# A change to a kernel

A Trainium2 kernel in raw Bass. Each change is traced through the code before it is run; then its result is given, and at the end why.

## The inputs

From the reference program:

~~~python
D_MODEL = 1024
BATCH = 1
SEQ = 1024
DEPTH = 1
MEM_LEN = 256
EXPAND = 2
D_MIX = EXPAND * D_MODEL
GLA_HEADS = 4
GLA_HEAD_K = 128
GLA_HEAD_V = 256
GLA_KEY_WIDTH = GLA_HEADS * GLA_HEAD_K
GLA_VAL_WIDTH = GLA_HEADS * GLA_HEAD_V
GLA_LOWRANK = 16
GLA_GATE_TAU = 16.0
HGRN_HEADS = 4
HGRN_HEAD_DIM = 128
HGRN_WIDTH = HGRN_HEADS * HGRN_HEAD_DIM
LB_FLOOR = 1e-30
XATTN_HEADS = 4
XATTN_HEAD_DIM = 128
XATTN_WIDTH = XATTN_HEADS * XATTN_HEAD_DIM
SPLIT_SIZES = (GLA_KEY_WIDTH, GLA_KEY_WIDTH, GLA_VAL_WIDTH, GLA_LOWRANK,
               HGRN_WIDTH, HGRN_WIDTH, HGRN_WIDTH,
               XATTN_WIDTH,
               D_MIX)
D_IN_PROJ = 6160
CHUNK = 16
NORM_EPS = 1e-6
PLE_DIM = 256
CHUNK_2 = 128
A_GROUPS = 8
A_GROUP_DIM = D_MODEL // A_GROUPS
A_WIDTH = A_GROUPS * A_GROUP_DIM
B_HEADS = 8
B_QK_DIM = 64
B_V_DIM = 2 * B_QK_DIM
B_QK_WIDTH = B_HEADS * 2 * B_QK_DIM
B_WIDTH = B_HEADS * B_V_DIM
Q_BLOCK = 128
ROPE_THETA = 10000.0
LN_EPS = 1e-5
RMS_EPS = 1e-5
def setup_inputs(seed=0):
    out = dict(first_inputs(seed))
    for name, value in second_inputs(seed + 1).items():
        if name != "x":
            out[name + "_2"] = value
    return out
def setup_inputs(seed=0):
    import zlib
    import numpy as np
    out = dict(_drawn_inputs(seed))
    spreads = {}
    factors = {'gla_b_gate': 3.449,
     'a_ln_g_2': 35.718,
     'a_ln_b_2': 64.0,
     'a_b_s_2': 8.0,
     'b_lam_q1_2': 3.693,
     'b_lam_k1_2': 8.0,
     'b_lam_q2_2': 64.0,
     'b_lam_k2_2': 64.0,
     'b_subln_g_2': 8.0}
    for name, (base, spread) in spreads.items():
        noise = np.random.default_rng([zlib.crc32(name.encode()), seed]).standard_normal(out[name].shape)
        drawn = base * np.exp(spread * noise) if base else spread * noise
        out[name] = __import__('jax').numpy.asarray(drawn.astype(out[name].dtype))
    for name, factor in factors.items():
        out[name] = (out[name] * factor).astype(out[name].dtype)
    return out
~~~

## The kernel

This version passes the check below. Parts that the changes do not touch are left out, as marked.

~~~python
from contextlib import ExitStack
import concourse.bass as bass
import concourse.mybir as mybir
import numpy as np
F32 = mybir.dt.float32
F32R = mybir.dt.float32r
I32 = mybir.dt.int32
ACT = mybir.ActivationFunctionType
ALU = mybir.AluOpType
AX = mybir.AxisListType
P = 128
TOK = 1024
D = 1024
KT = D // P
NT = TOK // P
HALF = 512
# ... lines 17 to 36 left out
B_HEADS = 8
# ... lines 38 to 51 left out
def build(nc, I, out):
# ... lines 53 to 67 left out
    with ctx:
# ... lines 69 to 129 left out
        with ExitStack() as own:
            X = sb("X", [P, NT, D], F32, own)
            with ExitStack() as part:
# ... lines 133 to 135 left out
                with ExitStack() as gone:
                    wple_lo = sb("wple_lo", [P, 2, D], F32R, gone)
                wple = sb("wple", [P, 2, D], F32, part)
                wple_hi = sb("wple_hi", [P, 2, HALF], F32R, part)
# ... lines 140 to 150 left out
            with ExitStack() as part:
                peg = sb("ple_gate", [P, 2, HALF], F32, part)
                mpb = sb("merge_b", [P, 2, HALF], F32, part)
                pT_hi, pT_lo = [sb(f"ple_{n}", [P, 2, 2, P], F32R, part) for n in ("hi", "lo")]
# ... lines 155 to 202 left out
        ps_fill = [ps_a[:, 0, :], ps_a[:, 1, :], ps_b[:, 0, :], ps_b[:, 1, :]]
# ... lines 204 to 280 left out
        def load_pair(sp, pair, whole=False):
# ... lines 282 to 307 left out
        def gemm_part(pe, s, it, b, i, part, filled=None):
# ... lines 309 to 315 left out
            if s.form == "F":
                f, h = i // 2, i % 2
                for k in range(part * KT // PARTS, (part + 1) * KT // PARTS):
                    wh, wl = [x[b][:, k, f * P:(f + 1) * P] for x in (w_hi, w_lo)]
                    ah, al = [x[:, k, h * HALF:(h + 1) * HALF] for x in (at_hi, at_lo)]
                    wait_filled(k, h)
                    nc.tensor.matmul(ps_gemm[i % 2], wh, ah, start=(k == 0), stop=False)
                    nc.tensor.matmul(ps_gemm[i % 2], wh, al, start=False, stop=False)
                    last = nc.tensor.matmul(ps_gemm[i % 2], wl, ah, start=False, stop=(k == KT - 1))
            else:
                for n in range(part * 2 * KT // PARTS, (part + 1) * 2 * KT // PARTS):
# ... lines 327 to 329 left out
                    wh, wl = [x[b][:, k, :] for x in (w_hi, w_lo)]
                    ah, al = [x[:, k, t * P:(t + 1) * P] for x in (at_hi, at_lo)]
                    wait_filled(k, t // CH)
                    nc.tensor.matmul(o, ah, wh, start=(k == 0), stop=False)
                    nc.tensor.matmul(o, ah, wl, start=False, stop=False)
                    last = nc.tensor.matmul(o, al, wh, start=False, stop=(k == KT - 1))
            if part == PARTS - 1:
                last.then_inc(tile_done, 1)
        def whole_tile(pe, s, it, b, i, filled=None):
# ... lines 339 to 391 left out
        def pair_tile(bank, h, k, n):
            o = bank.rearrange("p (b n) -> p b n", b=2)
            tok = slice((CH * h + n) * P, (CH * h + n + 1) * P)
            ah, al, wh, wl = at_hi[:, k, tok], at_lo[:, k, tok], w_hi2[:, :, k, :], w_lo2[:, :, k, :]
            nc.tensor.matmul(o, ah, wh, start=(k == 0), stop=False)
            nc.tensor.matmul(o, ah, wl, start=False, stop=False)
            return nc.tensor.matmul(o, al, wh, start=False, stop=(k == KT - 1))
# ... lines 399 to 414 left out
        def entry_pass(pe, g, banks, free, filled):
            for b in range(2):
                pe.wait_ge(w_split, g + b + 3)
                for n in range(CH):
# ... lines 419 to 422 left out
                    for k in range(KT):
                        if b == 0 and n == 0:
                            pe.wait_ge(fill_lo, filled + k + 1)
                        wh, wl, ah, al = w_hi[b][:, k, :], w_lo[b][:, k, :], at_hi[:, k, tok], at_lo[:, k, tok]
                        nc.tensor.matmul(o, ah, wh, start=(k == 0), stop=False)
                        nc.tensor.matmul(o, ah, wl, start=False, stop=False)
                        last = nc.tensor.matmul(o, al, wh, start=False, stop=(k == KT - 1))
# ... lines 430 to 554 left out
        def p0_act(act):
# ... lines 556 to 563 left out
            for n in range(2 * KT):
                act.wait_ge(fill_tp, n + 1)
                nc.scalar.activation(at_hi[:, n % KT, n // KT * HALF:(n // KT + 1) * HALF], ps_fill[n % 4], ACT.Copy,
# ... lines 567 to 587 left out
        def input_low(dve, n):
            k, h = n % KT, n // KT
            dve.wait_ge(fill_hi, n + 1)
            nc.vector.scalar_tensor_tensor(
                at_lo[:, k, half(h)], ps_fill[n % 4], cols[:, NORM + k:NORM + k + 1],
                at_hi[:, k, half(h)].bitcast(F32), ALU.mult, ALU.subtract).then_inc(fill_lo, 1)
# ... lines 594 to 598 left out
        def p0_dve(dve):
# ... lines 600 to 602 left out
            for k in range(KT):
                dve.wait_ge(mem_tp, k + 1)
                nc.vector.tensor_scalar(mem_t[:, k, :], ps_fill[k % 4][:, 0:MEM], cols[:, MEMN + k:MEMN + k + 1], None,
# ... lines 606 to 650 left out
        def p0_pe(pe):
            pe.wait_ge(consts_in, 48)
            pe.wait_ge(scaled, MT)
            for k in range(KT):
                if k >= 4:
                    pe.wait_ge(mem_ev, k - 3)
                for t in range(MT):
                    last = nc.tensor.transpose(ps_fill[k % 4][:, t * P:(t + 1) * P],
# ... lines 659 to 669 left out
        def fill_transposes(pe, x, n0, ready, before, halves_=range(2)):
            for n in range(halves_[0] * KT, (halves_[-1] + 1) * KT):
                fill_transpose(pe, x, n0, ready, before, n)
        def fill_transpose(pe, x, n0, ready, before, n):
# ... lines 674 to 678 left out
            for j in range(CH):
                last = nc.tensor.transpose(ps_fill[n % 4][:, j * P:(j + 1) * P],
# ... lines 681 to 904 left out
        def half(h):
            return slice(h * HALF, (h + 1) * HALF)
        def load_gates(sp, head, h):
            sp.dma_start(rb[:, half(h)], logg[bass.ds(row_of(sp, head), P), half(h)]).then_inc(r_in_b[h], 16)
        def load_qk(sp, row, mixer, h):
            for to, of in ((rq, mixer.q), (rk, mixer.k)):
                sp.dma_start(to[:, half(h)], of[bass.ds(row, P), half(h)]).then_inc(r_in_qk[h], 16)
        def load_values(sp, head, mixer, h):
            w = mixer.nv * P
            col = head * w + mixer.at if isinstance(head, int) else sp.snap(head * w + mixer.at)
            sp.dma_start(rv[:, CH * h:CH * (h + 1), 0:w], tok1[half(h), bass.ds(col, w)].rearrange("(t p) n -> p t n", p=P)
# ... lines 916 to 919 left out
        def load_gate(sp, head, mixer, h):
            rows = mixed(sp, head, mixer)
            sp.dma_start(rgt[:, h, 0:mixer.nv, :], feat1[GATE:GATE + 2 * D, half(h)][rows, :].rearrange("(v p) n -> p v n", p=P)
# ... lines 923 to 937 left out
        def store_mixed(sp, head, mixer, h):
            rows = mixed(sp, head, mixer)
            sp.dma_start(mixT[:, half(h)][rows, :].rearrange("(v p) n -> p v n", p=P), rmx[:, 0:mixer.nv, :]).then_inc(r_st, 16)
# ... lines 941 to 1306 left out
        def rest_load(sp, n):
# ... lines 1308 to 1310 left out
            sp.dma_start(rest_slots[slot], mixT[rows:rows + 2 * P, half(h)].rearrange("(a p) n -> p a n", p=P)
                         ).then_inc(part_in[slot], 16)
        def rest_slice(n, a):
            return cmx[:, a, half(n // 4)] if n % 4 == 3 else rest_slots[REST_SLOTS[n]][:, a, :]
        def rest_high(act, loads):
            for n in loads:
# ... lines 1317 to 1320 left out
                for a in range(2):
                    nc.scalar.activation(at_hi[:, n % 4 * 2 + a, half(n // 4)], rest_slice(n, a), ACT.Copy).then_inc(fill_hi, 1)
        def rest_low(dve, loads):
            for n in loads:
                for a in range(2):
                    k, here = n % 4 * 2 + a, half(n // 4)
# ... lines 1327 to 1475 left out
        LEFT, RIGHT = ps_fill, [ps_gemm[0], ps_gemm[1], ps_6, ps_7]
# ... lines 1477 to 1481 left out
        def fill_load(sp, slots, src, before, loads):
            for n in loads:
# ... lines 1484 to 1486 left out
                sp.dma_start(slots[n % 4], src[rows:rows + 2 * P, half(h)].rearrange("(a p) n -> p a n", p=P)
                             ).then_inc(part_in[n % 4], 16)
        def fill_high(act, slots, fills, loads):
            for n in loads:
                act.wait_ge(part_in[n % 4], 16 * (2 * fills + n // 4 + 2))
                for a in range(2):
                    nc.scalar.activation(at_hi[:, n % 4 * 2 + a, half(n // 4)], slots[n % 4][:, a, :], ACT.Copy).then_inc(fill_hi, 1)
        def fill_low(dve, slots, before, loads):
            for n in loads:
                for a in range(2):
                    k, here = n % 4 * 2 + a, half(n // 4)
# ... lines 1498 to 1530 left out
        def normed_high(act, fills):
            for n in fills:
                k, h = n % KT, n // KT
                act.wait_ge(fill_tp, 2 * KT + n + 1)
                nc.scalar.activation(at_hi[:, k, half(h)], ps_fill[n % 4], ACT.Copy).then_inc(fill_hi, 1)
        def normed_low(dve, fills):
            for n in fills:
                k, h = n % KT, n // KT
                dve.wait_ge(fill_hi, FILLED2 + n + 1)
                nc.vector.tensor_tensor(at_lo[:, k, half(h)], ps_fill[n % 4], at_hi[:, k, half(h)].bitcast(F32),
# ... lines 1541 to 1608 left out
        def quarter(x, kh, h):
            return x[:, kh * QUARTER:(kh + 1) * QUARTER, half(h)]
# ... lines 1611 to 1614 left out
        def quarter_product(pe, bank, left, right, start):
            (wh, wl), (ah, al) = left, right
            for k in range(QUARTER):
                c = slice(k * P, (k + 1) * P)
                nc.tensor.matmul(bank, wh[:, c], ah[:, k, :], start=(start and k == 0), stop=False, skip_group_check=True)
                nc.tensor.matmul(bank, wh[:, c], al[:, k, :], start=False, stop=False, skip_group_check=True)
                last = nc.tensor.matmul(bank, wl[:, c], ah[:, k, :], start=False, stop=(k == QUARTER - 1), skip_group_check=True)
# ... lines 1622 to 1721 left out
        def store_corner(act, m, corner):
# ... lines 1723 to 1729 left out
            act.dma_start(s.dest[row:row + P, half(h)], stage[:, corner, :]).then_inc(stored[corner], 16)
# ... lines 1731 to 1824 left out
        d_rq = sem("d_rq")
        d_rk = sem("d_rk")
# ... lines 1827 to 1886 left out
        def seventh_load(sp, h):
            sp.dma_start(out_slots[3][:, 0, :], ybT[6 * P:7 * P, half(h)]).then_inc(part_in[3], 16)
        def output_slice(k, h):
            return dy[:, half(h)] if k == B_HEADS - 1 else out_slots[k // 2][:, k % 2, :]
        def outputs_high(act, h, ks):
            for k in ks:
# ... lines 1893 to 1896 left out
                nc.scalar.activation(at_hi[:, k, half(h)], output_slice(k, h), ACT.Copy).then_inc(fill_hi, 1)
        def outputs_low(dve, h, ks):
            for k in ks:
                dve.wait_ge(fill_hi, FILLED3 + h * KT + k + 1)
                nc.vector.tensor_tensor(at_lo[:, k, half(h)], output_slice(k, h), at_hi[:, k, half(h)].bitcast(F32),
# ... lines 1902 to 2162 left out
            g = 0
            for qb in range(NT):
                if qb < NT - 1:
                    attention_scores(pe, it, qb + 1)
                slot_products(pe, it, before_turn(qb))
                pe.wait_ge(d_a, it * 8 + (qb + 2))
                pe.wait_ge(d_y, it * 8 + max(qb, 1))
                for j in range((qb + 4) // 4):
                    w = min(4, qb + 1 - 4 * j)
                    if j:
                        slot_products(pe, it, between_turns(qb))
                    pe.wait_ge(d_ate, it * AT_GROUPS + (g + 1))
                    for b in range(w):
                        kb = 4 * j + b
                        last = nc.tensor.transpose(ps_6[:, b * P:(b + 1) * P], da[:, kb * P:(kb + 1) * P], ident[:])
                    last.then_inc(d_at, 1)
                    g += 1
                slot_products(pe, it, before_output(qb))
                pe.wait_ge(d_ate, it * AT_GROUPS + (g + 1))
                if qb:
                    outputs_transpose(pe, it, qb - 1)
                if qb == 0:
                    pe.wait_ge(d_in_v, it * 16 + 16)
                pe.wait_ge(d_on, it * 8 + (qb + 1))
                for kb in range(qb + 1):
                    last = nc.tensor.matmul(ps_7[:, 0:P], daT[:, kb, :], dv[it % 2][:, kb, :], start=(kb == 0), stop=(kb == qb))
                last.then_inc(d_o, 1)
            if it < B_HEADS - 1:
                first_scores(pe, it + 1)
            slot_products(pe, it, LAST_SLOT)
            outputs_transpose(pe, it, NT - 1)
        def outputs_transpose(pe, it, qb):
            pe.wait_ge(d_on, it * 8 + (qb + 2))
            pe.wait_ge(d_y, it * 8 + (qb + 1))
            nc.tensor.transpose(ps_6[:, 0:P], don[:, qb % 2, :], ident[:]).then_inc(d_F, 1)
        def attention_scores(pe, it, qb):
            n = (qb + 1) * P
            if qb >= LONG:
                pe.wait_ge(d_e, it * 16 + (2 * qb + 2))
            elif qb >= 2:
                pe.wait_ge(d_e, it * 16 + (2 * (qb - 1) + 2))
            for a in range(0, n, HALF):
                w = min(HALF, n - a)
                for i, (q, k) in enumerate(((dqh, dkh), (dqh, dkl), (dql, dkh))):
                    for m, ps in enumerate((ps_a, ps_b)):
                        rows = slice(m * DK, (m + 1) * DK)
                        last = nc.tensor.matmul(scored(ps, qb)[:, a:a + w], q[rows, qb * P:(qb + 1) * P], k[rows, a:a + w],
                                                start=(i == 0), stop=(i == 2))
                        if i == 2 and a + w == n:
                            last.then_inc(d_s, 1)
        s_in_v, s_in_u = [[sem(f"{n}{p}") for p in range(2)] for n in ("s_in_v", "s_in_u")]
        s_in_z = sem("s_in_z")
        s_ws, s_vn, s_st1, s_rs, s_f = (sem(n) for n in ("s_ws", "s_vn", "s_st1", "s_rs", "s_f"))
        s_p = credited("s_p", "pe", 2)
        s_y = credited("s_y", "dve", 2)
        LOOP = NT // 4
        VALUES, GATES = ((1, 2, 3, 4), (1, 2, 5, 6)), ((6, 8), (4, 8))
        GATED, MIXED = (1, 4), (2, 3, 5, 6)
        def mixing_values(sp, it, p):
            row = it * (4 * P) + p * (2 * P) if isinstance(it, int) else sp.snap(it * (4 * P) + p * (2 * P))
            sp.dma_start(sv[p][:], tok2[bass.ds(row, 2 * P), VA:VA + D].rearrange("(c p) n -> p c n", p=P)
                         ).then_inc(s_in_v[p], 16)
        def mixing_gates(sp, it, p):
            row = it * (4 * P) + p * (2 * P) if isinstance(it, int) else sp.snap(it * (4 * P) + p * (2 * P))
            sp.dma_start(sz[:], feat2[ZA:ZA + D, bass.ds(row, 2 * P)].rearrange("(g p) n -> p g n", p=P)).then_inc(s_in_z, 16)
        def mixing_u(sp, it, p):
            here = slice(it * (4 * P) + p * (2 * P), it * (4 * P) + (p + 1) * (2 * P))
            sp.dma_start(branch[:, :, here], feat2[UA:UA + D, here].rearrange("(g p) n -> p g n", p=P)).then_inc(s_in_u[p], 16)
        def mixing_constants(sp):
            for to, of in ((sgb[:, 0, :], I["a_ln_g"].partition_broadcast(P)),
                           (sgb[:, 1, :], I["a_ln_b"].partition_broadcast(P)),
                           (sws[:].rearrange("p g n -> p (g n)"), I["ws"]), (swm, I["wmask"]),
                           (sbs[:].rearrange("p g n -> p (g n)"), I["bs"].partition_broadcast(P))):
                sp.dma_start(to, of).then_inc(consts_in, 16)
        def p7_sp(sp):
            for it in range(LOOP):
                if it:
                    sp.wait_ge(s_y, it * 4)
                    mixing_values(sp, it, 0)
                    sp.wait_ge(s_vn, it * 6 + (GATED[1] - 6))
# ... lines 2243 to 2248 stand in the diff
                    mixing_values(sp, it, 1)
                sp.wait_ge(s_vn, it * 6 + GATED[0])
                mixing_gates(sp, it, 1)
        def values_gelu(act, it, p):
            act.wait_ge(s_in_v[p], it * 16 + 16)
            for c in range(2):
                nc.scalar.activation(sv[p][:, c, :], sv[p][:, c, :], ACT.Gelu).then_inc(s_f, 1)
        def p7_act(act):
            beside_mixing.results(act, 0, 0)
            split_high(act, *ATT_BLOCKS[-1])
            values_gelu(act, 0, 1)
            for slot in (1, 2):
                beside_mixing.results(act, 0, slot)
            mixing_gelu(act, 0, 0)
            mixing_silu(act, 0, 0)
            beside_mixing.results(act, 0, 3)
            mixing_gelu(act, 0, 1)
            beside_mixing.results(act, 0, 4)
            mixing_silu(act, 0, 1)
# ... lines 2268 to 2273 stand in the diff
            act.wait_ge(s_y, NT + 2)
            branch_high(act, 1)
            split_high(act, gemm_b[0], 1, 1)
        def mixing_gelu(act, it, p):
            pair = branch[:, :, it * (4 * P) + p * (2 * P):it * (4 * P) + (p + 1) * (2 * P)]
            act.wait_ge(s_in_u[p], it * 16 + 16)
            nc.scalar.activation(pair, pair, ACT.Gelu).then_inc(s_f, 1)
        def mixing_silu(act, it, p):
            act.wait_ge(s_in_z, it * 32 + 16 * (p + 1))
            nc.scalar.activation(sz[:], sz[:], ACT.Silu).then_inc(s_f, 1)
        def mixing_act(act, it):
            for p in range(2):
                beside_mixing.results(act, it, 4 * p)
                mixing_gelu(act, it, p)
                beside_mixing.results(act, it, 4 * p + 1)
                mixing_silu(act, it, p)
# ... lines 2290 to 2295 stand in the diff
                    act.wait_ge(s_y, NT // 2 + 2)
                    branch_high(act, 0)
                    evacuate(act, gemm_b[0], it, 1, 3)
        def p7_pool(pool):
            slot_lows(pool, B_HEADS - 1, LAST_SLOT)
            for it in range(LOOP - 1):
                mixing_pool(pool, it, False)
            mixing_pool(pool, LOOP - 1, True)
        def mixing_pool(pool, it, last):
            for p in range(2):
                if p == 0:
                    deviations(pool, it, 1)
                elif not last:
                    deviations(pool, it + 1, 0)
                beside_mixing.lows(pool, it, 4 * p + 3)
        def deviations(pool, it, p):
            for c in range(2):
                pool.wait_ge(s_st1, it * 12 + (6 * p + 2 * c + 3))
                root(pool, small[:, 34 + 4 * c:35 + 4 * c], small[:, 33 + 4 * c:34 + 4 * c], E2, s_rs,
                     it * 8 + (4 * p + 2 * c + 1))
# ... lines 2316 to 2321 stand in the diff
        def mixing_dve(dve, it, last):
            if it == 0:
                branch_norm(dve, it, 1)
            branch_gate(dve, it, 0)
            branch_mixed(dve, it, 0)
# ... lines 2327 to 2332 stand in the diff
                branch_norm(dve, it + 1, 0)
            branch_mixed(dve, it, 3)
        def mixing_weights(dve):
            dve.wait_ge(consts_in, 48 + 48 + 80)
            for g in range(8):
                last = nc.vector.tensor_tensor(sws[:, g, :], sws[:, g, :], swm, ALU.mult)
            last.then_inc(s_ws, 1)
        def branch_norm(dve, it, p):
            branch_statistics(dve, it, p)
            branch_centre(dve, it, p)
            branch_scale(dve, it, p)
        def branch_statistics(dve, it, p):
            done = it * 12 + 6 * p
            for c in range(2):
                v = sv[p][:, c, :]
                dve.wait_ge(s_f, it * 8 + VALUES[it][2 * p + c])
                if c == 1:
                    dve.wait_ge(s_st1, done + 1)
                for n in range(2):
                    last = nc.vector.bn_stats(sst[:, c, n, :], v[:, n * HALF:(n + 1) * HALF])
                last.then_inc(s_st1, 1)
        def branch_centre(dve, it, p):
            done = it * 12 + 6 * p
            for c in range(2):
                v = sv[p][:, c, :]
                mean_var = small[:, 32 + 4 * c:34 + 4 * c]
                dve.wait_ge(s_st1, done + 2)
                nc.vector.bn_aggr(mean_var, sst[:, c].rearrange("p a n -> p (a n)")).then_inc(s_st1, 1)
                dve.wait_ge(s_st1, done + 2 * c + 3)
                nc.vector.scalar_tensor_tensor(v, v, mean_var[:, 0:1], sgb[:, 0, :], ALU.subtract, ALU.mult).then_inc(s_st1, 1)
        def branch_scale(dve, it, p):
            done = it * 12 + 6 * p
            for c in range(2):
                v = sv[p][:, c, :]
                dve.wait_ge(s_st1, done + 2 * c + 4)
                dve.wait_ge(s_rs, it * 8 + (4 * p + 2 * c + 2))
                nc.vector.scalar_tensor_tensor(v, v, small[:, 34 + 4 * c:35 + 4 * c], sgb[:, 1, :], ALU.mult,
                                               ALU.add).then_inc(s_ws, 1)
        def branch_gate(dve, it, p):
            pair = branch[:, :, bass.ds(it * (4 * P) + p * (2 * P), 2 * P)]
            dve.wait_ge(s_f, it * 8 + GATES[it][p])
            nc.vector.tensor_tensor(pair, pair, sz[:], ALU.mult).then_inc(s_vn, 1)
        def branch_mixed(dve, it, j):
            y = branch[:, :, bass.ds(it * (4 * P) + j * P, P)]
            mix = sv[j // 2][:, j % 2, :].rearrange("p (g n) -> p g n", n=P)
            dve.wait_ge(s_p, it * 4 + (j + 3))
            nc.vector.tensor_tensor(mix, (ps_a, ps_b)[j % 2][:].rearrange("p a (g n) -> p (a g) n", n=P), sbs[:], ALU.add).then_inc(s_vn, 1)
            dve.wait_ge(s_vn, it * 6 + MIXED[j])
            nc.vector.tensor_tensor(y, y, mix, ALU.mult).then_inc(s_y, 1)
        def branch_high(act, h):
            for k in range(KT):
                nc.scalar.activation(at_hi[:, k, half(h)], branch[:, k, half(h)], ACT.Copy).then_inc(fill_hi, 1)
        def branch_low(dve, before, h):
            for k in range(KT):
                dve.wait_ge(fill_hi, before + h * KT + k + 1)
                nc.vector.tensor_tensor(at_lo[:, k, half(h)], branch[:, k, half(h)], at_hi[:, k, half(h)].bitcast(F32),
                                        ALU.subtract).then_inc(fill_lo, 1)
        def p7_pe(pe):
            ready = lambda k, h: FILLED3 + h * KT + k
            with pe.Fori(0, LOOP) as it:
                for j in range(4):
                    beside_mixing.products(pe, it, 2 * j, ready)
                    if j < 3:
                        beside_mixing.products(pe, it, 2 * j + 1, ready)
                    pe.wait_ge(s_ws, it * 4 + (j + 2))
                    pe.wait_ge(s_y, it * 4 + (j + 1))
                    for g in range(8):
                        last = nc.tensor.matmul((ps_a, ps_b)[j % 2][:, g // 4, (g % 4) * P:(g % 4 + 1) * P],
                                                sv[j // 2][:, j % 2, g * P:(g + 1) * P], sws[:, g, :], start=True, stop=True)
                    last.then_inc(s_p, 1)
                beside_mixing.products(pe, it, 7, ready)
        m_in = [sem("m_in0"), sem("m_in1")]
        e_in = [sem("e_in0"), sem("e_in1")]
        m_gate, m_sum, e_gate, e_in_w, e_in_p = (sem(n) for n in ("m_gate", "m_sum", "e_gate", "e_in_w", "e_in_p"))
        ple_high, PLE_HIGHS = d_rk, 3 * B_HEADS
        ple_low, PLE_LOWS = d_rq, 3 * B_HEADS
        m_out = credited("m_out", "dve", 2)
        e_prod = credited("e_prod", "pe", 8)
        e_out = credited("e_out", "dve", 2)
        l_var, l_g, o_st = (sem(n) for n in ("l_var", "l_g", "o_st"))
        l_root, l_out = sem("l_root"), sem("l_out")
        def embedding_load(sp):
            sp.wait_ge(fill_lo, FILLED3 + 2 * KT)
            sp.dma_start(pT[:], I["pT"].rearrange("(k p) n -> p k n", p=P)).then_inc(e_in_p, 16)
            sp.dma_start(wple[:], I["w_ple"].rearrange("(k p) n -> p k n", p=P)).then_inc(e_in_w, 16)
        def p9_sp(sp):
            for it in range(2):
                for n in range(8):
                    row, tok = it * (4 * P) + n // 2 * P, half(n % 2)
                    sp.wait_ge(m_out, it * 8 + (n + 1))
                    for to, of in ((mga, feat2[GA:GA + D, tok]), (mgb, feat2[GB:GB + D, tok]), (mpb, prodB[:, tok])):
                        sp.dma_start(to[:, n % 2, :], of[row:row + P, :]).then_inc(m_in[n % 2], 16)
                    t = slice(n * P, (n + 1) * P)
                    sp.wait_ge(e_out, it * 8 + (n + 1))
                    sp.dma_start(peg[:, n % 2, :], tok2[t, PG:PG + D][:, half(it)]).then_inc(e_in[n % 2], 16)
                    sp.dma_start(X[:, n, half(it)], x2_dram[t, half(it)]).then_inc(e_in[n % 2], 16)
                    if n == 1:
                        load_pair(sp, it + (gemm_a[0].first // 2 + 1))
            sp.wait_ge(fill_lo, FILLED3 + 6 * KT)
            for n, of in enumerate(("ln_g", "ln_b")):
                sp.dma_start(bc[:, n, :], I[of].partition_broadcast(P)).then_inc(bc_in, 16)
            gemm_sp(sp, gemm_last)
            for t in range(NT):
# ... lines 2436 to 2457 stand in the diff
        LAST_TILES = ((0, 0), (0, 1), (1, 0), (1, 1), (0, 2), (1, 2), (0, 3), (1, 3))
        def last_tile(pe, n):
            g, (b, i) = gemm_last[1].first, LAST_TILES[n]
            if i == 0:
                pe.wait_ge(w_split, g + b + 3)
            pe.wait_ge(tile_out, 4 * g + n + 1)
            for j in range(2):
                tok = slice((2 * i + j) * P, (2 * i + j + 1) * P)
                o = ps_gemm[n % 2][:, j * CB:(j + 1) * CB]
                for k in range(KT):
                    wh, wl, ah, al = w_hi[b][:, k, :], w_lo[b][:, k, :], at_hi[:, k, tok], at_lo[:, k, tok]
                    nc.tensor.matmul(o, ah, wh, start=(k == 0), stop=False)
                    nc.tensor.matmul(o, ah, wl, start=False, stop=False)
                    last = nc.tensor.matmul(o, al, wh, start=False, stop=(k == KT - 1))
            last.then_inc(tile_done, 1)
        def ple_weights_high(act, it):
            if it == 0:
                act.wait_ge(e_in_w, 16)
            else:
                act.wait_ge(e_prod, 16)
            nc.scalar.activation(wple_hi[:], wple[:, :, half(it)], ACT.Copy).then_inc(ple_high, 1)
        def ple_weights_low(dve, it):
            dve.wait_ge(ple_high, PLE_HIGHS + 9 * it + 1)
            nc.vector.tensor_tensor(wple_lo[:, :, half(it)], wple[:, :, half(it)], wple_hi[:].bitcast(F32), ALU.subtract).then_inc(ple_low, 1)
        def ple_input_high(act, it, n):
            q = it * 8 + n
            if q == 0:
                act.wait_ge(e_in_p, 16)
            if q >= 2:
                act.wait_ge(e_prod, q + 7)
            nc.scalar.activation(pT_hi[:, n % 2], pT[:, :, n * P:(n + 1) * P], ACT.Copy).then_inc(ple_high, 1)
        def ple_input_low(dve, it, n):
            dve.wait_ge(ple_high, PLE_HIGHS + 9 * it + n + 2)
            nc.vector.tensor_tensor(pT_lo[:, n % 2], pT[:, :, n * P:(n + 1) * P], pT_hi[:, n % 2].bitcast(F32),
# ... lines 2492 to 2499 stand in the diff
                    for x in (mga, mgb):
                        nc.scalar.activation(x[:, n % 2, :], x[:, n % 2, :], ACT.Sigmoid).then_inc(m_gate, 1)
                    act.wait_ge(e_in[n % 2], it * 128 + 32 * (n // 2 + 1))
# ... lines 2503 to 2510 stand in the diff
            first_products(act, gemm_a)
            act.wait_ge(m_out, 2 * KT + 1)
            branch_high(act, 0)
            all_products(act, gemm_a)
            act.wait_ge(m_out, 2 * KT + 2)
            branch_high(act, 1)
# ... lines 2517 to 2524 stand in the diff
                        branch_low(dve, FILLED3 + 4 * KT, 0)
                    merge(dve, it, n)
            branch_low(dve, FILLED3 + 4 * KT, 1)
            dve.wait_ge(e_out, 2 * NT + 2)
            gemm_dve_add(dve, gemm_last[:1])
            dve.wait_ge(w_split, gemm_last[1].first + 3)
            split_low(dve, gemm_last[1].first // 2, 1)
            for n, (b, i) in enumerate(LAST_TILES):
                final_sum(dve, n)
                for t in (2 * i, 2 * i + 1):
                    if b:
                        link(dve, statistics(t, 3))
                        nc.vector.bn_aggr(lst[:, t, 0:2], lst[:, t, 4:28]).then_inc(l_var, 1)
                    else:
                        for part in range(3):
                            statistics(t, part)
                if b:
                    for t in (2 * i, 2 * i + 1):
                        centred(dve, t)
                    for t in (2 * i, 2 * i + 1):
                        normalized(dve, t)
        def merge(dve, it, n):
            s = gemm_a[0]
            a, b, p, e = mga[:, n % 2, :], mgb[:, n % 2, :], mpb[:, n % 2, :], peg[:, n % 2, :]
            to = branch[:, it * 4 + n // 2, half(n % 2)]
            dve.wait_ge(m_gate, it * 16 + (2 * n + 2))
            nc.vector.tensor_tensor(b, b, p, ALU.mult).then_inc(m_sum, 1)
            dve.wait_ge(tile_done, it * 8 + (4 * s.g0 + n + 9))
            nc.vector.tensor_tensor(a, a, ps_gemm[n % 2], ALU.mult).then_inc(tile_out, 1)
            dve.wait_ge(m_sum, it * 16 + (2 * n + 1))
            dve.wait_ge(tile_out, it * 8 + (4 * s.g0 + n + 3))
            nc.vector.tensor_tensor(to, a, b, ALU.add).then_inc(m_out, 1)
            if n < 7:
                ple_input_low(dve, it, n + 1)
            dve.wait_ge(e_gate, it * 8 + (n + 1))
            dve.wait_ge(e_prod, it * 8 + (n + 9))
            nc.vector.tensor_tensor(e, e, ps_fill[n % 2], ALU.mult).then_inc(m_sum, 1)
            dve.wait_ge(m_sum, it * 16 + (2 * n + 2))
            x = X[:, n, half(it)]
            nc.vector.scalar_tensor_tensor(x, x, ALPHA, e, ALU.mult, ALU.add).then_inc(e_out, 1)
            if (it, n) == (0, 7):
                ple_weights_low(dve, 1)
                ple_input_low(dve, 1, 0)
        def final_sum(dve, n):
            g, (b, i) = gemm_last[1].first, LAST_TILES[n]
            dve.wait_ge(tile_done, 4 * g + n + 9)
            x = X[:, 2 * i:2 * i + 2, (2 + b) * CB:(3 + b) * CB]
            nc.vector.tensor_tensor(x, ps_gemm[n % 2].rearrange("p (t n) -> p t n", t=2), x, ALU.add).then_inc(tile_out, 1)
            dve.wait_ge(tile_out, 4 * g + n + 3)
        def statistics(t, n):
            return nc.vector.bn_stats(lst[:, t, 4 + 6 * n:10 + 6 * n], X[:, t, n * CB:(n + 1) * CB])
        def centred(dve, t):
            if t == 0:
                dve.wait_ge(bc_in, 48)
            dve.wait_ge(l_var, t + 1)
            nc.vector.scalar_tensor_tensor(X[:, t, :], X[:, t, :], lst[:, t, 0:1], bc[:, 0, :], ALU.subtract,
                                           ALU.mult).then_inc(l_g, 1)
        def normalized(dve, t):
            dve.wait_ge(l_g, t + 1)
            dve.wait_ge(l_root, 2 * t + 2)
            nc.vector.scalar_tensor_tensor(X[:, t, :], X[:, t, :], lst[:, t, 2:3], bc[:, 1, :], ALU.mult,
                                           ALU.add).then_inc(l_out, 1)
        def p9_pool(pool):
            low_of(pool, gemm_a)
            split_low(pool, gemm_last[1].first // 2, 0)
            for t in range(NT):
                pool.wait_ge(l_var, t + 1)
                root(pool, lst[:, t, 2:3], lst[:, t, 1:2], E2, l_root, 2 * t + 1)
        block = ctx.enter_context(nc.Block())
        @block.sync
        def _(sp):
            give_credits(sp, "sp")
            p0_sp(sp)
            phase_end(sp, 1)
            p1_sp(sp)
            phase_end(sp, 2)
            p2_sp(sp)
            phase_end(sp, 3)
            p3_sp(sp)
            p4_sp(sp)
            phase_end(sp, 4)
            p5_sp(sp)
            all_stored(sp, gemm_before)
            phase_end(sp, 5)
# ... lines 2609 to 2615 stand in the diff
        @block.gpsimd
        def _(pool):
            give_credits(pool, "pool")
            p0_pool(pool)
            phase_end(pool, 1)
            low_of(pool, gemm1[:3])
            for b in range(2):
                split_low(pool, gemm1[3].first // 2 + 1, b)
            first_pool(pool)
            for b in range(2):
                split_low(pool, gemm1[3].first // 2 + 2, b)
            split_low(pool, REC_AT // 2, 0)
            phase_end(pool, 2)
            p2_pool(pool)
            phase_end(pool, 3)
            p3_pool(pool)
            p4_pool(pool)
            phase_end(pool, 4)
            p5_pool(pool)
            phase_end(pool, 5)
            p8_pool(pool)
            phase_end(pool, 6)
            p7_pool(pool)
            p9_pool(pool)
        @block.scalar
        def _(act):
            give_credits(act, "act")
            p0_act(act)
            phase_end(act, 1)
            p1_act(act)
            phase_end(act, 2)
            p2_act(act)
            phase_end(act, 3)
            p3_act(act)
            p4_act(act)
            phase_end(act, 4)
            p5_act(act)
            phase_end(act, 5)
            p8_act(act)
            phase_end(act, 6)
            p7_act(act)
            p9_act(act)
        @block.vector
        def _(dve):
            give_credits(dve, "dve")
            p0_dve(dve)
            phase_end(dve, 1)
            p1_dve(dve)
            phase_end(dve, 2)
            p2_dve(dve)
            phase_end(dve, 3)
            p3_dve(dve)
            p4_dve(dve)
            phase_end(dve, 4)
            p5_dve(dve)
            phase_end(dve, 5)
            p8_dve(dve)
            phase_end(dve, 6)
            p7_dve(dve)
            p9_dve(dve)
        @block.tensor
        def _(pe):
            give_credits(pe, "pe")
            p0_pe(pe)
            phase_left(pe)
            p1_pe(pe)
            phase_left(pe)
            p2_pe(pe)
            phase_left(pe)
            p3_pe(pe)
            p4_pe(pe)
            phase_left(pe)
            p5_pe(pe)
            phase_left(pe)
            p8_pe(pe)
            phase_left(pe)
            p7_pe(pe)
            p9_pe(pe)
def blocks(w, width=CB):
    k, n = w.shape
# ... lines 2696 to 2760 left out
    feed, I = {}, {}
# ... lines 2762 to 2764 left out
        I[name] = nc.dram_tensor(f"in_{name}", v.shape, mybir.dt.from_np(v.dtype), kind="ExternalInput").ap()
# ... lines 2766 to 2769 left out
~~~

## The check

Each version is built for the chip and then run in the instruction-level simulator with its race detector on. The run must end, and the outputs must be finite and agree with the reference within bounds. A version can fail by a data race, a semaphore race, a deadlock, NaN or inf, wrong values, a read of memory that it has not written, or a refusal by the build. The simulator fills memory that was never written with NaN and refuses most reads of bytes that still belong to an earlier tile. The race detector takes semaphore waits and drains, with what follows from them, as order. Queue order serves between TensorE's matmuls and transposes, except in the row-tile case below; on another engine it does not order a compute instruction's write after an earlier compute instruction's read, whatever the distance. It also counts as data races, when nothing orders them, two engines on one PSUM bank and 32-partition quadrant, reads included; two matmuls from different row tiles of one tiling mode into one bank and quadrant; and two Pool instructions in which different Q7 cores both read or both write the same 16 partitions, the cores being counted from each operand's start partition. A wait on an engine's compute instruction covers its earlier compute instructions. Most reads of SBUF or PSUM bytes last written under another tensor's name are refused, padding included.

## Change 1, to the kernel above

~~~diff
--- before.py
+++ after.py
@@ -2243,6 +2243,8 @@
                     mixing_gates(sp, it, 0)
                 mixing_u(sp, it, 0)
                 mixing_u(sp, it, 1)
+                if it:
+                    embedding_load(sp)
                 beside_mixing.weights(sp, it)
                 if it:
                     sp.wait_ge(s_y, it * 4 + 2)
@@ -2268,6 +2270,8 @@
             for slot in (5, 6):
                 beside_mixing.results(act, 0, slot)
             values_gelu(act, 1, 0)
+            ple_weights_high(act, 0)
+            ple_input_high(act, 0, 0)
             beside_mixing.results(act, 0, 7)
             mixing_act(act, LOOP - 1)
             all_products(act, gemm_b)
@@ -2290,6 +2294,8 @@
                 beside_mixing.results(act, it, 4 * p + 2)
                 if p == 0:
                     values_gelu(act, it, 1)
+                    ple_weights_high(act, 0)
+                    ple_input_high(act, 0, 0)
                     beside_mixing.results(act, it, 4 * p + 3)
                 else:
                     first_products(act, gemm_b)
@@ -2316,6 +2322,8 @@
         def p7_dve(dve):
             for it in range(LOOP - 1):
                 mixing_dve(dve, it, False)
+            ple_weights_low(dve, 0)
+            ple_input_low(dve, 0, 0)
             mixing_dve(dve, LOOP - 1, True)
             for h in range(2):
                 branch_low(dve, FILLED3 + 2 * KT, h)
@@ -2327,6 +2335,9 @@
             if it:
                 branch_norm(dve, it, 1)
             branch_mixed(dve, it, 1)
+            if last:
+                ple_weights_low(dve, 0)
+                ple_input_low(dve, 0, 0)
             branch_gate(dve, it, 1)
             branch_mixed(dve, it, 2)
             if not last:
@@ -2436,22 +2447,27 @@
                 sp.wait_ge(l_out, t + 1)
                 sp.dma_start(out[t * P:(t + 1) * P, :], X[:, t, :]).then_inc(o_st, 16)
             sp.wait_ge(o_st, 16 * NT)
+        def embedding_product(pe, it, n):
+            pe.wait_ge(e_out, it * 8 + (n + 1))
+            pe.wait_ge(ple_low, PLE_LOWS + 9 * it + n + 2)
+            for k in range(2):
+                ph, pl, wh, wl = pT_hi[:, n % 2, k, :], pT_lo[:, n % 2, k, :], wple_hi[:, k, :], wple_lo[:, k, half(it)]
+                nc.tensor.matmul(ps_fill[n % 2], ph, wh, start=(k == 0), stop=False)
+                nc.tensor.matmul(ps_fill[n % 2], ph, wl, start=False, stop=False)
+                last = nc.tensor.matmul(ps_fill[n % 2], pl, wh, start=False, stop=(k == 1))
+            last.then_inc(e_prod, 1)
         def p9_pe(pe):
             pe.wait_ge(s_y, NT + 2)
             s = gemm_a[0]
             for it in range(2):
                 for n in range(8):
+                    if not it:
+                        embedding_product(pe, it, n)
                     for part in range(PARTS):
                         gemm_part(pe, s, it, n // 4, n % 4, part,
                                   (lambda k, h: FILLED3 + (2 + h) * KT + k) if n < 4 else None)
-                    pe.wait_ge(e_out, it * 8 + (n + 1))
-                    pe.wait_ge(ple_low, PLE_LOWS + 9 * it + n + 2)
-                    for k in range(2):
-                        ph, pl, wh, wl = pT_hi[:, n % 2, k, :], pT_lo[:, n % 2, k, :], wple_hi[:, k, :], wple_lo[:, k, half(it)]
-                        nc.tensor.matmul(ps_fill[n % 2], ph, wh, start=(k == 0), stop=False)
-                        nc.tensor.matmul(ps_fill[n % 2], ph, wl, start=False, stop=False)
-                        last = nc.tensor.matmul(ps_fill[n % 2], pl, wh, start=False, stop=(k == 1))
-                    last.then_inc(e_prod, 1)
+                    if it:
+                        embedding_product(pe, it, n)
             gemm_pe(pe, gemm_last[:1], lambda k, h: FILLED3 + (4 + h) * KT + k)
             for n in range(len(LAST_TILES)):
                 last_tile(pe, n)
@@ -2492,8 +2508,6 @@
                                     ALU.subtract).then_inc(ple_low, 1)
         def p9_act(act):
             s = gemm_a[0]
-            ple_weights_high(act, 0)
-            ple_input_high(act, 0, 0)
             for it in range(2):
                 for n in range(8):
                     act.wait_ge(m_in[n % 2], it * 192 + 48 * (n // 2 + 1))
@@ -2503,8 +2517,13 @@
                     nc.scalar.activation(peg[:, n % 2, :], peg[:, n % 2, :], ACT.Sigmoid).then_inc(e_gate, 1)
                     if n < 7:
                         ple_input_high(act, it, n + 1)
+                    if n < 7:
+                        ple_input_high(act, it, n + 1)
                     if n % 4 == 3 and (it, n) != (1, 7):
                         split_high(act, s, it, n // 4)
+                    if (it, n) == (0, 7):
+                        ple_weights_high(act, 1)
+                        ple_input_high(act, 1, 0)
                     if (it, n) == (0, 7):
                         ple_weights_high(act, 1)
                         ple_input_high(act, 1, 0)
@@ -2517,8 +2536,6 @@
             split_high(act, s, 1, 1)
             gemm_act(act, gemm_last[:1])
         def p9_dve(dve):
-            ple_weights_low(dve, 0)
-            ple_input_low(dve, 0, 0)
             for it in range(2):
                 for n in range(8):
                     if (it, n) == (1, 7):
@@ -2609,7 +2626,6 @@
             p8_sp(sp)
             phase_end(sp, 6)
             p7_sp(sp)
-            embedding_load(sp)
             all_stored(sp, gemm_b)
             sp.wait_ge(s_y, NT + 2)
             p9_sp(sp)
~~~

### Trace

1. Hunks in the diff's order.
   - `p7_sp`: `embedding_load(sp)` moves into trip `it` = 1. Touches `pT`, `wple`, `e_in_p`, `e_in_w`, and a wait on `fill_lo`.
   - `p7_act`: adds `ple_weights_high(act, 0)` and `ple_input_high(act, 0, 0)` after `values_gelu(act, 1, 0)`. Writes `wple_hi` and `pT_hi[:, 0]`; two increments of `ple_high`.
   - `mixing_act`, `p == 0`: adds the same two calls after `values_gelu(act, it, 1)`.
   - `p7_dve`: adds `ple_weights_low(dve, 0)` and `ple_input_low(dve, 0, 0)` before the last `mixing_dve`. Reads `wple_hi`, `pT_hi[:, 0]`; writes `wple_lo`, `pT_lo[:, 0]`; two increments of `ple_low`.
   - `mixing_dve`, `last`: the same two calls after `branch_mixed(dve, it, 1)`.
   - `p9_pe`: `embedding_product` factored out; before the gemm tile for `it` = 0, after it for `it` = 1. Banks `ps_fill[0..1]`, semaphore `e_prod`.
   - `p9_act`: the two opening calls go; `ple_input_high(act, it, n + 1)` now stands twice, and so does the `(0, 7)` block.
   - `p9_dve`: its two opening calls go.
   - Sync block: the old `embedding_load` call goes.

2. Does the moved `embedding_load` block SP for ever? `LOOP` is `NT // 4` = 2, so it runs once, at `it` = 1. Before it stand `sp.wait_ge(s_y, 4)` and `sp.wait_ge(s_vn, 6 + (4 - 6))`, that is 4. `s_y` starts with 2 credits, so 4 means `branch_mixed(0, 0)` and `(0, 1)` are done. `s_vn` = 4 is the increment of `branch_gate(0, 1)`, which needs `s_f` = 8 from `mixing_silu(act, 0, 1)`. That call precedes the new ACT calls. The remaining wait is `fill_lo` at `FILLED3 + 2 * KT`; `outputs_low` covers `FILLED3 + h * KT + k`, but its call sites are left out. `p7_pe` uses the same range as its `ready`, so nothing printed makes this wait depend on the new ACT instructions.

3. Can the first new ACT call hang? `ple_weights_high(act, 0)` waits `e_in_w` 16, given by the load in step 2, and `ple_input_high(act, 0, 0)` waits `e_in_p` 16. Neither load waits on anything ACT does later. The DVE calls then wait `PLE_HIGHS + 1` and `PLE_HIGHS + 2`, which ACT's first pair gives. No cycle appears.

4. Operands and space: no allocation is added, and the engines and operand forms are those of the moved lines. Whether `wple_hi`, `wple_lo`, `pT_hi` and `pT_lo` share bytes with buffers of the mixing phase depends on allocation lines left out; no finding is rested on that.

5. How often is each buffer now produced? On ACT, `p7_act` calls the pair once directly. It then calls `mixing_act(act, LOOP - 1)`, whose `p == 0` branch calls it again. So `wple_hi` and `pT_hi[:, 0]` are each written twice, and `ple_high` goes to `PLE_HIGHS + 4`. On DVE, the pair runs before `mixing_dve(dve, LOOP - 1, True)` and again inside it, since `last` is True. So `ple_low` goes to `PLE_LOWS + 4`. The passing code has one pair on each.

6. Is ACT's second write of `wple_hi` ordered after DVE's first read? The read is `wple_hi[:].bitcast(F32)` in `ple_weights_low(dve, 0)`, which stands after `mixing_dve(0)` and waits only `ple_high >= PLE_HIGHS + 1`. Its completion is told by `ple_low`, and no printed ACT line waits on `ple_low`; `ple_weights_high(act, 0)` waits only `e_in_w`.
   - The indirect paths: ACT's second pair stands after `values_gelu(act, 1, 1)`, which waits `s_in_v[1]` 32. That load follows `sp.wait_ge(s_y, 6)`, the increment of `branch_mixed(0, 3)` (2 + 4). That is the last instruction of `mixing_dve(0)`, just before the DVE read, so it does not cover the read.
   - `mixing_gelu(1, 0)` and `mixing_silu(1, 0)` wait on loads that follow `s_vn` 4 or nothing later.
   - `beside_mixing.results(1, 0..2)` depends on products. PE reaches slot 2 after `s_ws` 6 and `s_y` 5; `branch_norm(1, 0)` inside `mixing_dve(0)` already takes `s_ws` to 7, so neither covers the read. The body of `results` is left out; its other waits cannot be listed.

7. Is DVE's second read ordered against ACT's second write? `mixing_dve(1)` runs `branch_norm(1, 1)` and waits `s_f` 8 + 6 = 14, the last increment of `values_gelu(act, 1, 1)`. ACT's second `ple_weights_high` comes immediately after that gelu. DVE then runs `branch_mixed(1, 1)` and `ple_weights_low(dve, 0)`, whose wait `PLE_HIGHS + 1` was met by the first write. The second write is value `PLE_HIGHS + 3`, which no wait here names. `branch_mixed(1, 1)` waits `s_p` 4 + 4, a PE count. PE needs ACT's gelu results for `j` = 2 and 3 through `s_ws`, but nothing after that gelu for `j` = 1. So an ACT write and a DVE read of the same `wple_hi` bytes have no order in either direction. The same holds for `pT_hi[:, 0]`, waited at `PLE_HIGHS + 2` while its rewrite gives `PLE_HIGHS + 4`. The Trainium skill's architecture overview says engines run in parallel and meet only at semaphores, so queue positions on two engines give no help. This is a data race in the printed lines.

8. What do the surplus counts do later? In `p9_pe`, `it` = 0, `n` = 1, `embedding_product` waits `ple_low >= PLE_LOWS + 3`. That is already met by 4, before `ple_input_low(dve, 0, 1)` in `merge(0, 0)`. `e_out` 2 is met by its credits. So PE can read `pT_hi[:, 1]` and `pT_lo[:, 1]` before they are written: a second race, and possibly a read of unwritten bytes. For `n` = 2 the wait is `PLE_LOWS + 4`, again satisfied early.

9. The duplicated `ple_input_high(act, it, n + 1)` for `it` = 0, `n` = 0 writes `pT_hi[:, 1]` twice. `ple_input_low(dve, 0, 1)` waits `PLE_HIGHS + 3`, already passed at `PLE_HIGHS + 4`, so even the first write is not awaited. The duplicated `(0, 7)` block repeats the clash on `wple_hi`: its repeat waits `e_prod` 16, which was met before the first copy.

10. Does the moved product itself hang? For `n` = 2, `it` = 0, it needs `e_out` 3, from `merge(0, 0)`, which needs `e_prod` 9 and gemm tile 0, both issued earlier on PE. This closes. Semaphore races: the printed increments of `ple_high` here are all ACT's and those of `ple_low` all DVE's, so the surplus makes counts wrong rather than ambiguous.

11. Ranking. The unordered ACT rewrite of `wple_hi` and `pT_hi[:, 0]` against the DVE reads (steps 6 and 7) comes first, in the mixing phase. It holds whatever the timing, since no wait names the second write. The early PE reads (step 8) could show as unwritten memory, but come later. The forecast is a data race reported by the detector.

Verdict before the run: it fails with a data race (chance of passing: 2 in 100).

### Result

The version failed with a data race.

~~~text
RaceCondition: Single-core race (core 0)
READ(wple) without proper synchronization with prior op WRITE(wple_lo) which is DVE instruction #2444, but this READ is only synchronized with DVE instructions through #2443.
Prior Instruction I-10645 : DVE TensorTensor wait:S[d_rk]>=25 out=[dt.float32r@wple_lo_set:[[2048, 128], [1024, 2], [1, 512]]] in=[dt.float32@wple_set:[[2048, 128], [1024, 2], [1, 512]], dt.float32@wple_hi_set:[[1024, 128], [1, 1024]]] op=AluOpType.subtract  update:S[d_rq]++1
Current Instruction I-5725 : ACT Activation wait:S[e_in_w]>=16 out=[dt.float32r@wple_hi_set:[[1024, 128], [1, 1024]]] in=[dt.float32@wple_set:[[2048, 128], [1024, 2], [1, 512]], 0, 1, 0] func=ActivationFunctionType.Copy  update:S[d_rk]++1
~~~

## Trying a fix

The message sets an ACT read of `wple`, waiting `e_in_w` >= 16, against DVE write #2444 of `wple_lo`, covered only through #2443. DVE's wait `d_rk` >= 25 is `PLE_HIGHS` + 1, 24 + 1. `wple_lo` is allocated in `gone` and released before `wple`, so likely both use the same bytes: the low split destroys its source. Step 5's second call in `mixing_act` therefore rereads `wple` after the first `ple_weights_low`, with only the load awaited. The calls added in `p7_act` and `p7_dve` make the second pairs. Each split must run once; a wait would only let ACT read overwritten bytes. Keeping the later pairs leaves the fewest new overlaps with mixing. The doubled input split and doubled `(0, 7)` block in `p9_act` are the same slip.

~~~diff
--- before.py
+++ after.py
@@ -2271,6 +2271,4 @@
                 beside_mixing.results(act, 0, slot)
             values_gelu(act, 1, 0)
-            ple_weights_high(act, 0)
-            ple_input_high(act, 0, 0)
             beside_mixing.results(act, 0, 7)
             mixing_act(act, LOOP - 1)
@@ -2323,6 +2321,4 @@
             for it in range(LOOP - 1):
                 mixing_dve(dve, it, False)
-            ple_weights_low(dve, 0)
-            ple_input_low(dve, 0, 0)
             mixing_dve(dve, LOOP - 1, True)
             for h in range(2):
@@ -2518,11 +2514,6 @@
                     if n < 7:
                         ple_input_high(act, it, n + 1)
-                    if n < 7:
-                        ple_input_high(act, it, n + 1)
                     if n % 4 == 3 and (it, n) != (1, 7):
                         split_high(act, s, it, n // 4)
-                    if (it, n) == (0, 7):
-                        ple_weights_high(act, 1)
-                        ple_input_high(act, 1, 0)
                     if (it, n) == (0, 7):
                         ple_weights_high(act, 1)
~~~

Each weight half and input tile is now split once per engine, so `ple_high` and `ple_low` again gain nine per trip and every wait names its own producer. The early product closes: product 2 needs `e_out` 3 from `merge(0, 0)`, whose tile is already issued. The remaining risk is the earlier load and splits writing bytes that a left-out buffer still uses during mixing. That was hidden by the first race, but a pass remains likelier. Chance of passing: 77 in 100.

The patched version passed the check.

The run confirms that the message's fault goes once the repeated calls go; the patched version was not run on a chip. The patch cures the fault. It gives up only the earlier of the two places for the first splits; keeping the `p7_act` and `p7_dve` pairs instead would also leave one pair per engine, but no run tested that. That the later pairs leave "the fewest new overlaps with mixing" rests on left-out allocations. No run tested the `p9_act` hunk alone.

## Why change 1 failed

A buffer that is split in place holds its source only until the low half lands on it, so every read of the source must be ordered before that write. The rule comes from the shared bytes and from the Trainium skill's architecture overview, by which unsynchronized access from two engines is a real hazard. Before the change, one ACT call and one DVE call per half protected these lines: DVE's wait put the only ACT read before the overwrite. A chip would be harmed (not run): once overwritten, `wple_hi` would be rebuilt from the low residue.

The trace in hindsight. The forecast of a data race was right. Step 6 decided it and holds: it finds that ACT's second call is covered only up to `branch_mixed(0, 3)`, "just before the DVE read, so it does not cover the read". Its bytes were another conflict of likely the same two instructions: `wple_hi`, not `wple` overlaid by `wple_lo`. That overlay, which the `gone` block suggests and the message confirms by setting a read of `wple` against a write of `wple_lo`, appears in no step. Step 6 left the body of `results` open; the message settles that nothing there covers the DVE instruction. Step 4 rested no finding on byte sharing with buffers of the mixing phase, and did not look at `wple` against `wple_lo`, whose allocations are printed. Steps 7 to 9 name further faults that no run shows; the patched version has none of them, since the repeated calls are gone and the counts fit again.

To carry over. When a change repeats or moves a producer call, check whether its consumer overwrites the source in place through a second tensor name whose bytes it shares. If it does, every read of the source, the repeat included, must be ordered before the overwrite; a repeat that waits for the overwrite's semaphore is ordered, but reads lost data.
